# Hybrid layer: gated linear recurrence, state-space scan and convolutional feed-forward

A Trainium2 kernel in Tile, and a series of changes to it. Each change is traced through the code, then its result is given.

The kernel normalises and transposes 1032 tokens (1024 prompt, 8 decode) into split fp32r pairs `hT_hi` and `hT_lo`, and, apart from dt (two matmuls per slice) and `w_down` (four quarters of 258 columns), every projection runs as three matmuls per 128-row slice over three chunks of 344 columns. The state-space part walks eight chunks of 128 tokens per group in `ssd_step`: it adds a masked product within the chunk and a term from the carried state `S[g]`, and `ssm_gate` gates the sum. `head` builds a gated linear recurrence from scores on seven doubling levels, merged into `am` under the `mlev` and `mge8` masks. Both parts go through `mix_d` into `w_out`, a convolutional feed-forward and a final norm. Tags give each tile one of a fixed number of slots, and the tracked reads and writes of each tile order the engines by semaphores.

## The kernel

This version passes the check below.

~~~python
from contextlib import ExitStack
import concourse.bass as bass
import concourse.tile as tile
from concourse import mybir
from concourse._compat import with_exitstack
from concourse.masks import make_identity
F32 = mybir.dt.float32
F32R = mybir.dt.float32r
U8 = mybir.dt.uint8
AF = mybir.ActivationFunctionType
ALU = mybir.AluOpType
PSUM = bass.MemoryType.PSUM
DRAM = bass.MemoryType.DRAM
P = 128
DM = 1024
T = 1024
ND = 8
NT = T + ND
CH = 344
NCH = 3
KT = DM // P
H = 8
SH = 16
CHUNK = 128
NC = T // CHUNK
DFF = 2816
FT = DFF // P
XT = 12
EPS = 1e-6
UW = 1060
RND = 4
NBANK = {"mx": 4, "nx": 1}
HW = NT // 2
QW = HW // 2
TAGS = {"hT": (NT, 16), "big": (1056, 10), "e": (UW, 2), "z": (384, 4), "g": (NT, 1), "s": (HW, 13),
        "d": (HW, 4), "ld": (512, 2)}
OFF_Q, OFF_F, OFF_I, OFF_G = 0, 1024, 2048, 3072
OFF_Z, OFF_X, OFF_DT = 4096, 5120, 6656
@with_exitstack
def hybrid_layer(
    ctx: ExitStack, tc: tile.TileContext,
    x_prompt, x_sample, state_hgrn, state_ssm, state_conv_ssm, state_conv_ffn,
    norm1_w, w_in, hgrn_lb, hgrn_norm_w, ssm_conv_w, ssm_conv_b, ssm_dt_bias,
    ssm_a_log, ssm_d, ssm_norm_w, w_out, norm2_w, w_up, ffn_conv_w, ffn_conv_b,
    w_down, final_norm_w,
    y_prompt, y_sample, hgrn_prompt, hgrn_sample, ssm_prompt, ssm_sample,
    cs_prompt, cs_sample, cf_prompt, cf_sample,
):
    nc = tc.nc
    V, A, G, PE, SP = nc.vector, nc.scalar, nc.gpsimd, nc.tensor, nc.sync
    const = ctx.enter_context(tc.tile_pool(name="const", bufs=1))
    wpool = ctx.enter_context(tc.tile_pool(name="wpool", bufs=2))
    small = ctx.enter_context(tc.tile_pool(name="small", bufs=2))
    psmm = ctx.enter_context(tc.tile_pool(name="psmm", bufs=3, space=PSUM))
    psmx = ctx.enter_context(tc.tile_pool(name="psmx", bufs=5, space=PSUM))
    dram = ctx.enter_context(tc.tile_pool(name="dscr", bufs=1, space=DRAM))
    cnt = [0]
    def nm(s):
        cnt[0] += 1
        return f"{s}_{cnt[0]}"
    work = ctx.enter_context(tc.tile_pool(name="work", bufs=1))
    def tl(tag, name, dt=F32):
        w, n = TAGS[tag]
        return work.tile([P, w], dt, tag=tag, bufs=n, name=nm(name))
    def half(name):
        return tl("s", name)[:, :512]
    def bank(s, tag="mx"):
        return psmx.tile([P, 512], F32, tag=tag, bufs=NBANK[tag], name=nm(s))
    def mm(out, lhsT, rhs, start=True, stop=True):
        PE.matmul(out, lhsT, rhs, start=start, stop=stop)
    xT_d = dram.tile([KT, P, NT], F32, name="xT_d")
    hT_hi = [tl("hT", "hh", F32R) for _ in range(KT)]
    hT_lo = [tl("hT", "hl", F32R) for _ in range(KT)]
    xtm = []
    def load_x(i):
        n = P if i < 8 else ND
        xt = tl("big", "xt")[:, :DM]
        SP.dma_start(xt[:n], x_prompt[0, i * P:(i + 1) * P, :] if i < 8 else x_sample[:, 0, :])
        xtm.append((xt, i * P, n))
    def first_norm(tiles):
        xs = []
        for i in tiles:
            xt, t0, n = xtm[i]
            xn = [half("xn"), half("xn")]
            ss = small.tile([P, 4], F32, tag="ss", bufs=4, name=nm("ss"))
            for i in range(2):
                A.activation(xn[i][:n], xt[:n, i * 512:(i + 1) * 512], AF.Square, accum_out=ss[:n, i:i + 1])
            V.tensor_tensor(ss[:n, 2:3], ss[:n, 0:1], ss[:n, 1:2], op=ALU.add)
            A.activation(ss[:n, 3:4], ss[:n, 2:3], AF.Sqrt, bias=epsc[:n], scale=1.0 / DM)
            V.reciprocal(ss[:n, 3:4], ss[:n, 3:4])
            for i in range(2):
                V.tensor_scalar(xn[i][:n], xt[:n, i * 512:(i + 1) * 512], ss[:n, 3:4], None, op0=ALU.mult)
            xs.append((xn, t0, n))
        c0, c1 = xs[0][1], xs[-1][1] + xs[-1][2]
        for k in range(KT):
            tp = bank("tp")
            for xn, t0, n in xs:
                PE.transpose(tp[:, t0 - c0:t0 - c0 + n], xn[k // 4][:n, (k % 4) * P:(k % 4 + 1) * P], ident[:n, :n])
            A.activation(hT_hi[k][:, c0:c1], tp[:, :c1 - c0], AF.Copy, scale=col("n1", k))
            V.scalar_tensor_tensor(hT_lo[k][:, c0:c1], tp[:, :c1 - c0], col("n1", k),
                                   hT_hi[k][:, c0:c1].bitcast(F32), op0=ALU.mult, op1=ALU.subtract)
    def residual(tiles):
        c0 = xtm[tiles[0]][1]
        c1 = xtm[tiles[-1]][1] + xtm[tiles[-1]][2]
        for k in range(KT):
            tp = bank("xtp")
            for i in tiles:
                xt, t0, n = xtm[i]
                PE.transpose(tp[:, t0 - c0:t0 - c0 + n], xt[:n, k * P:(k + 1) * P], ident[:n, :n])
            xr = tl("z", "xr")[:, :c1 - c0]
            V.tensor_copy(xr, tp[:, :c1 - c0])
            SP.dma_start(xT_d[k, :, c0:c1], xr)
    ident = const.tile([P, P], F32, name="ident")
    make_identity(nc, ident)
    ones = const.tile([P, P], F32, name="ones")
    G.memset(ones, 1.0)
    tri = const.tile([P, P], F32, name="tri")
    G.affine_select(tri, ones, pattern=[[1, P]], compare_op=ALU.is_ge, fill=0.0, base=0, channel_multiplier=-1)
    epsc = const.tile([P, 1], F32, name="epsc")
    G.memset(epsc, EPS)
    def block_lower(dst, src, b):
        G.affine_select(
            dst.rearrange("p (c t) -> p c t", t=b), src.rearrange("p (c t) -> p c t", t=b),
            pattern=[[b, P // b], [0, b]], compare_op=ALU.is_gt, fill=0.0, base=0, channel_multiplier=-1)
    mge8 = const.tile([P, P], F32, name="mge8")
    block_lower(mge8, ones, 8)
    lowf = tl("e", "lowf")[:, :4 * P].rearrange("p (a t) -> p a t", t=P)
    block_lower(lowf[:, 1, :], ones, 1)
    block_lower(lowf[:, 2, :], ones, 2)
    block_lower(lowf[:, 3, :], ones, 4)
    mlev = const.tile([P, 3, P], U8, name="mlev")
    for i in range(3):
        nxt = lowf[:, i + 2, :] if i < 2 else mge8
        V.tensor_tensor(mlev[:, i, :], lowf[:, i + 1, :], nxt, op=ALU.subtract)
    vrows = tl("e", "vrows")[:, :2 * P].rearrange("p (a t) -> p a t", t=P)
    G.memset(vrows, 0.0)
    vlay = {}
    def vec(name, ap2d, half, row):
        n = ap2d.shape[0]
        G.dma_start(vrows[row:row + n, half, :], ap2d)
        vlay[name] = half * P + row
        return row + n
    for i in range(3):
        load_x(i)
    r = vec("n1", norm1_w[0].rearrange("(a b) -> a b", b=P), 0, 0)
    r = vec("lb", hgrn_lb.rearrange("r (a b) -> (r a) b", b=P), 0, r)
    r = vec("cw", ssm_conv_w[0].rearrange("r (a b) -> (r a) b", b=P), 0, r)
    r = vec("cb", ssm_conv_b[0].rearrange("(a b) -> a b", b=P), 0, r)
    r = vec("hn", hgrn_norm_w, 0, r)
    r = vec("sn", ssm_norm_w[0].rearrange("(a b) -> a b", b=P), 0, r)
    r = vec("n2", norm2_w[0].rearrange("(a b) -> a b", b=P), 0, r)
    r = vec("fw", ffn_conv_w[0].rearrange("r (a b) -> (r a) b", b=P), 1, 0)
    r = vec("fb", ffn_conv_b[0].rearrange("(a b) -> a b", b=P), 1, r)
    vps = bank("vps")
    for i in range(2):
        PE.transpose(vps[:, i * P:(i + 1) * P], vrows[:, i, :], ident)
    vcol = const.tile([P, 2 * P], F32, name="vcol")
    V.tensor_copy(vcol, vps[:, :2 * P])
    def col(name, i=0):
        c = vlay[name] + i
        return vcol[:, c:c + 1]
    for i in range(3, 9):
        load_x(i)
    for tiles in ((0, 1, 2), (3, 4, 5), (6, 7, 8)):
        first_norm(tiles)
        residual(tiles)
    def wload(src, kt, m=P):
        ws = wpool.tile([P, KT * P], F32, tag="ws", bufs=2, name=nm("ws"))
        wh = wpool.tile([P, KT * P], F32R, tag="wh", bufs=2, name=nm("wh"))
        wl = wpool.tile([P, KT * P], F32R, tag="wl", bufs=2, name=nm("wl"))
        n = kt * m
        SP.dma_start(ws[:, :n].rearrange("p (k m) -> p k m", m=m), src.rearrange("(k p) m -> p k m", p=P))
        A.copy(wh[:, :n], ws[:, :n])
        V.tensor_tensor(wl[:, :n], ws[:, :n], wh[:, :n].bitcast(F32), op=ALU.subtract)
        return (wh[:, :n].rearrange("p (k m) -> p k m", m=m), wl[:, :n].rearrange("p (k m) -> p k m", m=m))
    def prod(w, m0, m1, hi, lo, cs, s="mm"):
        ps = psmm.tile([P, 512], F32, tag="mm", name=nm(s))
        out = ps[:m1 - m0, :cs.stop - cs.start]
        kt = len(hi)
        for k in range(kt):
            mm(out, w[0][:, k, m0:m1], hi[k][:, cs], start=(k == 0), stop=False)
            mm(out, w[0][:, k, m0:m1], lo[k][:, cs], start=False, stop=False)
            mm(out, w[1][:, k, m0:m1], hi[k][:, cs], start=False, stop=(k == kt - 1))
        return out
    chunks = [slice(c * CH, (c + 1) * CH) for c in range(NCH)]
    def in_tile(off):
        w = wload(w_in[0, :, off:off + P], KT)
        for c, cs in enumerate(chunks):
            yield c, cs, prod(w, 0, P, hT_hi, hT_lo, cs)
    def conv_state(src2d, nrow, ntile, name):
        out = const.tile([P, ntile, nrow], F32, name=name)
        for j0 in range(0, ntile, 4):
            nj = min(4, ntile - j0)
            rt = half("rt")
            SP.dma_start(rt[:nrow, :nj * P], src2d[:, j0 * P:(j0 + nj) * P])
            ps = bank("cst", "nx")
            for j in range(nj):
                PE.transpose(ps[:, j * nrow:(j + 1) * nrow], rt[:nrow, j * P:(j + 1) * P], ident[:nrow, :nrow])
            V.tensor_copy(out[:, j0:j0 + nj, :], ps[:, :nj * nrow].rearrange("p (j r) -> p j r", r=nrow))
        return out
    bufT = conv_state(state_conv_ssm[0].rearrange("b r d -> (b r) d"), 24, XT, "bufT")
    Xg = [[None] * 4 for _ in range(2)]
    BT, CT, S = [None, None], [None, None], [None, None]
    last11 = const.tile([P, XT, 11], F32, name="last11")
    mix_d = dram.tile([16, P, NT], F32, name="mix_d")
    bc_d = dram.tile([4, ND, P], F32, name="bc_d")
    def conv_tail(acc, ext, nw, wname, bname, j, ntile, n):
        V.tensor_scalar(acc[:, :n], ext[:, :n], col(wname, j), col(bname, j), op0=ALU.mult, op1=ALU.add)
        for q in range(1, nw):
            V.scalar_tensor_tensor(acc[:, :n], ext[:, q:q + n], col(wname, q * ntile + j), acc[:, :n],
                                   op0=ALU.mult, op1=ALU.add)
    def xbc_tile(j):
        ext = tl("e", "ext")
        G.memset(ext[:, 0:3], 0.0)
        dreg = ext[:, 3 + T:3 + T + 32].rearrange("p (b r) -> p b r", r=4)
        G.tensor_copy(dreg[:, :, 0:3], bufT[:, j, :].rearrange("p (b r) -> p b r", r=3))
        for c, cs, ps in in_tile(OFF_X + j * P):
            e = min(cs.stop, T)
            A.copy(ext[:, 3 + cs.start:3 + e], ps[:, :e - cs.start])
            if c == 2:
                V.tensor_copy(dreg[:, :, 3:4], ps[:, T - cs.start:].unsqueeze(2))
                V.tensor_copy(last11[:, j, :], ps[:, CH - 11:])
        n = T + 32
        acc = tl("big", "xbc")
        conv_tail(acc, ext, 4, "cw", "cb", j, XT, n)
        A.activation(acc[:, :T], acc[:, :T], AF.Silu)
        A.activation(acc[:, T:NT], acc[:, T + 3:T + 32:4], AF.Silu)
        return acc
    def ssm_in(g):
        BT[g] = xbc_tile(8 + g)
        CT[g] = xbc_tile(10 + g)
        for i in range(4):
            Xg[g][i] = xbc_tile(g * 4 + i)
    ssm_in(0)
    wdt_s = tl("e", "wdt_s")[:, :KT * 16].rearrange("p (k m) -> p k m", m=16)
    wdt = const.tile([P, KT, 32], F32R, name="wdt")
    SP.dma_start(wdt_s, w_in[0, :, OFF_DT:OFF_DT + 16].rearrange("(k p) m -> p k m", p=P))
    A.copy(wdt[:, :, 0:16], wdt_s)
    V.tensor_tensor(wdt[:, :, 16:32], wdt_s, wdt[:, :, 0:16].bitcast(F32), op=ALU.subtract)
    dtr = tl("e", "dtr")
    G.memset(dtr[:, :NT], 0.0)
    for c, cs in enumerate(chunks):
        ps = psmm.tile([P, 512], F32, tag="mm", name=nm("dt"))
        for k in range(KT):
            mm(ps[:32, :CH], wdt[:, k, :], hT_hi[k][:, cs], start=(k == 0), stop=False)
            mm(ps[:32, :CH], wdt[:, k, :], hT_lo[k][:, cs], start=False, stop=(k == KT - 1))
        A.copy(dtr[:32, cs], ps[:32, :CH])
    sel = const.tile([P, 16], F32, name="sel")
    G.memset(sel, 0.0)
    V.tensor_tensor(sel, ident[:, 0:16], ident[:, 16:32], op=ALU.add)
    dps = bank("dps", "nx")
    NDT = 9 * 16
    for i in range(9):
        n = P if i < 8 else ND
        if i == 8:
            V.memset(dps[:, 128:NDT], 0.0)
        mm(dps[:n, i * 16:(i + 1) * 16], dtr[:, i * P:i * P + n], sel)
    bias_bc = const.tile([P, 16], F32, name="bias_bc")
    SP.dma_start(bias_bc, ssm_dt_bias.to_broadcast([P, 16]))
    alog_bc = const.tile([P, 16], F32, name="alog_bc")
    SP.dma_start(alog_bc, ssm_a_log.to_broadcast([P, 16]))
    d_bc = const.tile([P, 8], F32, name="d_bc")
    for h2 in range(2):
        SP.dma_start(d_bc[h2 * 64:(h2 + 1) * 64, :],
                     ssm_d.rearrange("o (j h) -> o h j", h=2)[:, h2, :].to_broadcast([64, 8]))
    def bc16(ap, n):
        return ap.unsqueeze(1).to_broadcast([P, n, 16])
    dt = const.tile([P, NDT], F32, name="dt")
    dt3 = dt.rearrange("p (c h) -> p c h", h=16)
    spx = tl("e", "spx")[:, :4 * NDT].rearrange("p (a t) -> p a t", t=NDT)
    xx, ee, s1, s2 = (spx[:, i, :] for i in range(4))
    V.tensor_tensor(xx.rearrange("p (c h) -> p c h", h=16), dps[:, :NDT].rearrange("p (c h) -> p c h", h=16),
                    bc16(bias_bc, 9), op=ALU.add)
    V.tensor_scalar(ee, xx, -1.0, None, op0=ALU.mult)
    V.tensor_tensor(ee, ee, xx, op=ALU.min)
    A.activation(ee, ee, AF.Exp)
    V.tensor_scalar(s1, ee, 2.0, None, op0=ALU.add)
    V.reciprocal(s1, s1)
    V.tensor_tensor(s1, s1, ee, op=ALU.mult)
    V.tensor_tensor(s2, s1, s1, op=ALU.mult)
    NTERM = 9
    V.tensor_scalar(ee, s2, 2.0 / (2 * NTERM + 1), 2.0 / (2 * NTERM - 1), op0=ALU.mult, op1=ALU.add)
    for i in range(NTERM - 2, -1, -1):
        V.tensor_tensor(ee, ee, s2, op=ALU.mult)
        V.tensor_scalar(ee, ee, 2.0 / (2 * i + 1), None, op0=ALU.add)
    V.tensor_tensor(ee, ee, s1, op=ALU.mult)
    V.scalar_tensor_tensor(dt, xx, 0.0, ee, op0=ALU.max, op1=ALU.add)
    av = const.tile([P, NDT], F32, name="av")
    A.activation(alog_bc, alog_bc, AF.Exp)
    V.tensor_scalar(alog_bc, alog_bc, -1.0, None, op0=ALU.mult)
    V.tensor_tensor(av.rearrange("p (c h) -> p c h", h=16), dt3, bc16(alog_bc, 9), op=ALU.mult)
    cps = bank("cps", "nx")
    mm(cps[:, 0:P], tri, av[:, 0:P])
    mm(cps[:, P:2 * P], ones, av[:, 0:P])
    cst = const.tile([P, P], F32, name="cst")
    V.tensor_copy(cst, cps[:, 0:P])
    dec = const.tile([P, P], F32, name="dec")
    V.tensor_tensor(dec, cps[:, P:2 * P], cst, op=ALU.subtract)
    A.activation(dec, dec, AF.Exp)
    etot = const.tile([P, P], F32, name="etot")
    A.activation(etot, cps[:, P:2 * P], AF.Exp)
    csT_ps = bank("csT", "nx")
    PE.transpose(csT_ps[:, 0:P], cst, ident)
    csT = tl("e", "csT")[:, :2 * P].rearrange("p (a t) -> p a t", t=P)
    A.copy(csT[:, 0, :], csT_ps[:, 0:P])
    A.activation(csT[:, 1, :], csT_ps[:, 0:P], AF.Exp)
    cs_d = dram.tile([2, P, P], F32, name="cs_d")
    for i in range(2):
        SP.dma_start(cs_d[i], csT[:, i, :])
    ddx = const.tile([ND, 2, 16], F32, name="ddx")
    V.tensor_copy(ddx[:, 0, :], dt[:ND, P:NDT])
    A.activation(ddx[:, 1, :], av[:ND, P:NDT], AF.Exp)
    dd_ps = bank("dd", "nx")
    PE.transpose(dd_ps[:32, :ND], ddx.rearrange("p a h -> p (a h)"), ident[:ND, :ND])
    ddT = const.tile([32, ND], F32, name="ddT")
    V.tensor_copy(ddT, dd_ps[:32, :ND])
    dd_d = dram.tile([2, 16, ND], F32, name="dd_d")
    SP.dma_start(dd_d.rearrange("a h b -> (a h) b"), ddT)
    ddb = const.tile([P, 2, 8, ND], F32, name="ddb")
    for a in range(2):
        for h2 in range(2):
            SP.dma_start(ddb[h2 * 64:(h2 + 1) * 64, a],
                         dd_d[a].rearrange("(j h) b -> h j b", h=2)[h2:h2 + 1].to_broadcast([64, 8, ND]))
    def ssd_step(g, c):
        tsl = slice(c * P, (c + 1) * P)
        hc = c * 16 + g * 8
        def b64(t):
            return t[:, hc:hc + 8].unsqueeze(2).to_broadcast([P, 8, 64])
        def h64(t):
            return t.rearrange("p (h q) -> p h q", q=64)
        bg = bank("bg")
        PE.transpose(bg[:, 0:P], BT[g][:, tsl], ident)
        mm(bg[:, P:2 * P], BT[g][:, tsl], CT[g][:, tsl])
        bt = small.tile([P, 2, P], F32, tag="bt", name=nm("bt"))
        A.copy(bt[:, 0, :], bg[:, 0:P])
        V.tensor_tensor(bt[:, 1, :], bg[:, P:2 * P], tri, op=ALU.mult)
        xp = bank("xp")
        for i in range(4):
            PE.transpose(xp[:, i * P:(i + 1) * P], Xg[g][i][:, tsl], ident)
        xdt, xde = half("xdt"), half("xde")
        V.tensor_tensor(h64(xdt), h64(xp), b64(dt), op=ALU.mult)
        G.tensor_tensor(h64(xde), h64(xdt), b64(dec), op=ALU.mult)
        yd = bank("yd")
        for q in range(2):
            csb = half("csb")
            csb3 = csb.rearrange("p (h l) -> p h l", l=P)
            h0 = hc + q * 4
            SP.dma_start(csb, cs_d[0, h0:h0 + 4, :].rearrange("h l -> (h l)").unsqueeze(0).to_broadcast([P, 512]))
            for h in range(4):
                V.tensor_scalar(csb3[:, h, :], csb3[:, h, :], cst[:, h0 + h:h0 + h + 1], 0.0,
                                op0=ALU.subtract, op1=ALU.min)
            A.activation(csb, csb, AF.Exp)
            V.tensor_tensor(csb3, csb3, bt[:, 1:2, :].to_broadcast([P, 4, P]), op=ALU.mult)
            for h in range(4):
                hh = q * 4 + h
                mm(yd[(hh % 2) * 64:(hh % 2) * 64 + 64, (hh // 2) * P:(hh // 2 + 1) * P],
                   xdt[:, hh * 64:(hh + 1) * 64], csb3[:, h, :])
        Xc = [Xg[g][i][:, tsl] for i in range(4)]
        for i in range(4):
            V.scalar_tensor_tensor(Xc[i], Xc[i], d_bc[:, g * 4 + i:g * 4 + i + 1],
                                   yd[:, i * P:(i + 1) * P], op0=ALU.mult, op1=ALU.add)
        if c:
            ecs = half("ecs")
            ecs3 = ecs.rearrange("p (j l) -> p j l", l=P)
            for h2 in range(2):
                SP.dma_start(ecs3[h2 * 64:(h2 + 1) * 64],
                             cs_d[1, hc:hc + 8, :].rearrange("(j h) l -> h j l", h=2)[h2:h2 + 1]
                             .to_broadcast([64, 4, P]))
            yo = bank("yo")
            for i in range(4):
                mm(yo[:, i * P:(i + 1) * P], S[g][:, i * P:(i + 1) * P], CT[g][:, tsl])
            V.tensor_tensor(ecs, yo, ecs, op=ALU.mult)
            for i in range(4):
                G.tensor_tensor(Xc[i], Xc[i], ecs3[:, i, :], op=ALU.add)
        st = bank("st")
        mm(st, bt[:, 0, :], xde)
        if c:
            Sn = half("S")
            G.tensor_tensor(h64(Sn), h64(S[g]), b64(etot), op=ALU.mult)
            V.tensor_tensor(Sn, Sn, st, op=ALU.add)
        else:
            Sn = half("S")
            V.tensor_copy(Sn, st)
        S[g] = Sn
    def ssm_state_out(g):
        ps = bank("sT")
        for i in range(4):
            PE.transpose(ps[:, i * P:(i + 1) * P], S[g][:, i * P:(i + 1) * P], ident)
        so = half("so")
        V.tensor_copy(so, ps)
        SP.dma_start(ssm_prompt[0, 0, g * 8:(g + 1) * 8].rearrange("(i h) p n -> (h p) i n", h=2),
                     so.rearrange("p (i n) -> p i n", n=P))
    def d4(t):
        return t.rearrange("p (b n) -> p b n", n=P)
    def cb(t):
        return t.unsqueeze(2).to_broadcast([P, 4, P])
    def decode_bc(g):
        bcps = bank("bc", "nx")
        for i, src in enumerate((BT[g], CT[g])):
            PE.transpose(bcps[:ND, i * P:(i + 1) * P], src[:, T:NT], ident)
        bcr = small.tile([ND, 2 * P], F32, tag="bcr", bufs=1, name=nm("bcr"))
        V.tensor_copy(bcr, bcps[:ND, :2 * P])
        SP.dma_start(bc_d[2 * g:2 * g + 2].rearrange("i b n -> b i n"), bcr.rearrange("b (i n) -> b i n", n=P))
    def ssm_decode(g):
        for i in range(4):
            j = g * 4 + i
            xdd = small.tile([P, 2, ND], F32, tag="xdd", name=nm("xdd"))
            xdec = Xg[g][i][:, T:NT]
            V.tensor_tensor(xdd[:, 0, :], xdec, ddb[:, 0, j, :], op=ALU.mult)
            for b0 in (0, 4):
                bs = slice(b0, b0 + 4)
                Bb, Cb = tl("d", "Bb")[:, :512], tl("d", "Cb")[:, :512]
                for t_, r in ((Bb, 2 * g), (Cb, 2 * g + 1)):
                    SP.dma_start(t_, bc_d[r, bs].rearrange("b n -> (b n)").unsqueeze(0).to_broadcast([P, 512]))
                Sd = tl("ld", "Sd")
                SP.dma_start(d4(Sd), state_ssm[0, bs, 2 * j:2 * j + 2].rearrange("b h p n -> (h p) b n"))
                G.tensor_tensor(d4(Sd), d4(Sd), cb(ddb[:, 1, j, bs]), op=ALU.mult)
                V.tensor_tensor(d4(Bb), d4(Bb), cb(xdd[:, 0, bs]), op=ALU.mult)
                V.tensor_tensor(Sd, Sd, Bb, op=ALU.add)
                SP.dma_start(ssm_sample[0, bs, 2 * j:2 * j + 2].rearrange("b h p n -> (h p) b n"), d4(Sd))
                G.tensor_tensor(Cb, Sd, Cb, op=ALU.mult)
                V.tensor_reduce(xdd[:, 1, bs], d4(Cb), axis=mybir.AxisListType.X, op=ALU.add)
            V.scalar_tensor_tensor(xdec, xdec, d_bc[:, j:j + 1], xdd[:, 1, :], op0=ALU.mult, op1=ALU.add)
    def rstd_of(dst, ps, n):
        A.activation(dst, ps, AF.Ln, bias=epsc, scale=1.0 / n)
        A.activation(dst, dst, AF.Exp, scale=-0.5)
    def ssm_gate(g):
        acc = tl("g", "gacc")
        for i in range(4):
            j = g * 4 + i
            for c, cs, ps in in_tile(OFF_Z + j * P):
                Y = Xg[g][i][:, cs]
                sz = tl("z", "sz")[:, :CH]
                A.activation(sz, ps, AF.Silu)
                V.tensor_tensor(Y, Y, sz, op=ALU.mult)
                if i == 0:
                    A.activation(acc[:, cs], Y, AF.Square)
                else:
                    A.activation(sz, Y, AF.Square)
                    G.tensor_tensor(acc[:, cs], acc[:, cs], sz, op=ALU.add)
        for c, cs in enumerate(chunks):
            ps = bank("ms", "nx")
            mm(ps[:, :CH], ones, acc[:, cs])
            rstd_of(acc[:, cs], ps[:, :CH], 512)
        for i in range(4):
            j = g * 4 + i
            Y = Xg[g][i][:, :NT]
            V.scalar_tensor_tensor(Y, Y, col("sn", j), acc[:, :NT], op0=ALU.mult, op1=ALU.mult)
            SP.dma_start(mix_d[8 + j], Y)
    def ssm_conv_state():
        for j0 in range(0, XT, 4):
            ps = bank("l11", "nx")
            for j in range(4):
                PE.transpose(ps[:11, j * P:(j + 1) * P], last11[:, j0 + j, :], ident)
            csr = small.tile([16, 512], F32, tag="csr", bufs=1, name=nm("csr"))
            V.tensor_copy(csr[:11, :512], ps[:11, :])
            cl = slice(j0 * P, (j0 + 4) * P)
            SP.dma_start(cs_prompt[0, 0, :, cl], csr[0:3, :512])
            SP.dma_start(cs_sample[0, :, 2, cl], csr[3:11, :512])
        SP.dma_start(cs_sample[0, :, 0:2, :], state_conv_ssm[0, :, 1:3, :])
    def ssd(g):
        for c in range(NC):
            ssd_step(g, c)
        ssm_state_out(g)
    ssd(0)
    decode_bc(0)
    ssm_in(1)
    ssd(1)
    decode_bc(1)
    ssm_decode(0)
    ssm_gate(0)
    lbt = const.tile([P, 4, 8], F32, name="lbt")
    lo0, lo1 = vlay["lb"], vlay["lb"] + 8
    V.tensor_tensor(lbt[:, 0, :], vcol[:, lo0:lo0 + 8], vcol[:, lo1:lo1 + 8], op=ALU.max)
    V.tensor_tensor(lbt[:, 1, :], vcol[:, lo0:lo0 + 8], lbt[:, 0, :], op=ALU.subtract)
    V.tensor_tensor(lbt[:, 2, :], vcol[:, lo1:lo1 + 8], lbt[:, 0, :], op=ALU.subtract)
    A.activation(lbt[:, 1:3, :], lbt[:, 1:3, :], AF.Exp)
    V.tensor_tensor(lbt[:, 3, :], lbt[:, 1, :], lbt[:, 2, :], op=ALU.add)
    V.reciprocal(lbt[:, 3, :], lbt[:, 3, :])
    V.tensor_tensor(lbt[:, 0, :], lbt[:, 1, :], lbt[:, 3, :], op=ALU.mult)
    V.tensor_scalar(lbt[:, 1, :], lbt[:, 0, :], -1.0, 1.0, op0=ALU.mult, op1=ALU.add)
    eye8 = const.tile([P, ND, ND], F32, name="eye8")
    G.memset(eye8, 1.0)
    G.affine_select(eye8, eye8, pattern=[[1, ND], [-1, ND]], compare_op=ALU.is_equal, fill=0.0, base=0,
                    channel_multiplier=0)
    vd_d = dram.tile([H, ND, P], F32, name="vd_d")
    def m4(m):
        return m.unsqueeze(1).to_broadcast([P, 4, P])
    blk = [slice(i * P, (i + 1) * P) for i in range(4)]
    def head(h):
        f, k, q, v, sg = (tl("big", n) for n in ("f", "k", "q", "v", "sg"))
        for c, cs, ps in in_tile(OFF_F + h * P):
            A.activation(f[:, cs], ps, AF.Sigmoid)
        V.tensor_scalar(f[:, :NT], f[:, :NT], lbt[:, 1, h:h + 1], lbt[:, 0, h:h + 1], op0=ALU.mult, op1=ALU.add)
        V.tensor_scalar(k[:, :NT], f[:, :NT], -1.0, 1.0, op0=ALU.mult, op1=ALU.add)
        for c, cs, ps in in_tile(OFF_Q + h * P):
            A.activation(q[:, cs], ps, AF.Silu)
        for c, cs, ps in in_tile(OFF_I + h * P):
            A.copy(v[:, cs], ps)
        dps = bank("vd", "nx")
        PE.transpose(dps[:ND, :P], v[:, T:NT], ident)
        vd = small.tile([ND, P], F32, tag="vd", name=nm("vd"))
        V.tensor_copy(vd, dps[:ND, :P])
        SP.dma_start(vd_d[h], vd)
        qb = small.tile([P, ND, ND], F32, tag="qb", name=nm("qb"))
        V.tensor_tensor(qb, eye8, q[:, T:NT].unsqueeze(2).to_broadcast([P, ND, ND]), op=ALU.mult)
        ops = bank("od", "nx")
        for b0 in (0, 4):
            bs = slice(b0, b0 + 4)
            ds = slice(T + b0, T + b0 + 4)
            Sd, vb = tl("ld", "Sh"), tl("d", "vb")[:, :512]
            SP.dma_start(d4(Sd), state_hgrn[0, bs, h].rearrange("b k v -> k b v"))
            SP.dma_start(vb, vd_d[h, bs].rearrange("b n -> (b n)").unsqueeze(0).to_broadcast([P, 512]))
            G.tensor_tensor(d4(vb), d4(vb), cb(k[:, ds]), op=ALU.mult)
            V.tensor_tensor(d4(Sd), d4(Sd), cb(f[:, ds]), op=ALU.mult)
            G.tensor_tensor(Sd, Sd, vb, op=ALU.add)
            SP.dma_start(hgrn_sample[0, bs, h].rearrange("b k v -> k b v"), d4(Sd))
            for b in range(4):
                mm(ops[:ND, :P], qb[:, b0 + b, :], d4(Sd)[:, b, :], start=(b0 + b == 0), stop=(b0 + b == ND - 1))
        odr = small.tile([ND, P], F32, tag="odr", name=nm("odr"))
        V.tensor_copy(odr, ops[:ND, :P])
        dps = bank("odp", "nx")
        PE.transpose(dps[:, :ND], odr, ident[:ND, :ND])
        od = small.tile([P, 2, ND], F32, tag="dsq", name=nm("od"))
        V.tensor_copy(od[:, 0, :], dps[:, :ND])
        A.activation(od[:, 1, :], dps[:, :ND], AF.Square)
        dps = bank("dms", "nx")
        mm(dps[:, :ND], ones, od[:, 1, :])
        rstd_of(od[:, 1, :], dps[:, :ND], P)
        qh, kh, fh = ([t[:, hf * 512:(hf + 1) * 512] for hf in range(2)] for t in (q, k, f))
        vt, am, tt, ms, kt, SS, sq, big = ([None, None] for _ in range(8))
        for hf in range(2):
            vt[hf] = half("vt")
            ps = bank("vtp")
            for i in range(4):
                PE.transpose(ps[:, blk[i]], v[:, hf * 512 + i * P:hf * 512 + (i + 1) * P], ident)
            A.copy(vt[hf], ps)
        def scores(hf, s):
            ps = bank(s)
            for i in range(4):
                mm(ps[:, blk[i]], kh[hf][:, blk[i]], qh[hf][:, blk[i]])
            return ps
        for hf in range(2):
            am[hf], tt[hf] = half("am"), half("tt")
            ps = scores(hf, "a0")
            V.tensor_tensor(d4(am[hf]), d4(ps), m4(ident), op=ALU.mult)
            V.tensor_tensor(qh[hf], qh[hf], fh[hf], op=ALU.mult)
        Tc, toff = list(fh), 0
        for lv in range(7):
            hh = 1 << lv
            nb = 512 // (2 * hh)
            for hf in range(2):
                if lv < 3:
                    ps = scores(hf, "al")
                    V.copy_predicated(d4(am[hf]), m4(mlev[:, lv, :]), d4(ps))
                elif lv == 3:
                    big[hf] = scores(hf, "a8")
                else:
                    for i in range(4):
                        for b in range(P // (2 * hh)):
                            s0 = b * 2 * hh
                            mm(big[hf][s0:s0 + hh, i * P + s0 + hh:i * P + s0 + 2 * hh],
                               kh[hf][:, i * P + s0:i * P + s0 + hh], qh[hf][:, i * P + s0 + hh:i * P + s0 + 2 * hh])
                    if lv == 6:
                        ms[hf] = half("ms")
                        V.tensor_tensor(d4(ms[hf]), d4(big[hf]), m4(mge8), op=ALU.mult)
                        G.tensor_tensor(am[hf], am[hf], ms[hf], op=ALU.add)
                q4 = qh[hf].rearrange("p (n two h) -> p n two h", two=2, h=hh)
                k4 = kh[hf].rearrange("p (n two h) -> p n two h", two=2, h=hh)
                T3 = Tc[hf].rearrange("p (n two) -> p n two", two=2)
                V.tensor_tensor(k4[:, :, 0, :], k4[:, :, 0, :], T3[:, :, 1:2].to_broadcast([P, nb, hh]), op=ALU.mult)
                V.tensor_tensor(q4[:, :, 1, :], q4[:, :, 1, :], T3[:, :, 0:1].to_broadcast([P, nb, hh]), op=ALU.mult)
                Tn = tt[hf][:, toff:toff + nb]
                V.tensor_tensor(Tn, T3[:, :, 0], T3[:, :, 1], op=ALU.mult)
                Tc[hf] = Tn
            toff += nb
        for hf in range(2):
            kt[hf] = half("kt")
            ps = bank("ktp")
            for i in range(4):
                PE.transpose(ps[:, blk[i]], kh[hf][:, blk[i]], ident)
            A.copy(kt[hf], ps)
        Sprev, before = None, [[], []]
        for hf in range(2):
            SS[hf] = half("SS")
            ps = bank("kv")
            for i in range(4):
                mm(ps[:, blk[i]], kt[hf][:, blk[i]], vt[hf][:, blk[i]])
            for i in range(4):
                before[hf].append(Sprev)
                if Sprev is None:
                    V.tensor_copy(SS[hf][:, blk[i]], ps[:, blk[i]])
                else:
                    V.scalar_tensor_tensor(SS[hf][:, blk[i]], Sprev, Tc[hf][:, i:i + 1], ps[:, blk[i]],
                                           op0=ALU.mult, op1=ALU.add)
                Sprev = SS[hf][:, blk[i]]
        SP.dma_start(hgrn_prompt[0, 0, h], Sprev)
        for c, cs, ps in in_tile(OFF_G + h * P):
            A.activation(sg[:, cs], ps, AF.Silu)
        for hf in range(2):
            oh = sg[:, hf * 512:(hf + 1) * 512]
            ps = bank("o")
            for i in range(4):
                mm(ps[:, blk[i]], vt[hf][:, blk[i]], am[hf][:, blk[i]], stop=before[hf][i] is None)
                if before[hf][i] is not None:
                    mm(ps[:, blk[i]], before[hf][i], qh[hf][:, blk[i]], start=False)
            sq[hf] = half("sq")
            A.activation(sq[hf], ps, AF.Square)
            V.scalar_tensor_tensor(oh, ps, col("hn"), oh, op0=ALU.mult, op1=ALU.mult)
            ps = bank("hms")
            mm(ps, ones, sq[hf])
            rstd_of(sq[hf], ps, P)
            G.tensor_tensor(oh, oh, sq[hf], op=ALU.mult)
        oh = sg[:, T:NT]
        V.scalar_tensor_tensor(oh, od[:, 0, :], col("hn"), oh, op0=ALU.mult, op1=ALU.mult)
        V.tensor_tensor(oh, oh, od[:, 1, :], op=ALU.mult)
        SP.dma_start(mix_d[h], sg[:, :NT])
    for h in range(H):
        head(h)
        if h == 0:
            ssm_decode(1)
            ssm_gate(1)
            ssm_conv_state()
    xT = [None] * KT
    def split(src, hi, lo):
        A.copy(hi, src)
        V.tensor_tensor(lo, src, hi.bitcast(F32), op=ALU.subtract)
    for r0 in (8, 12, 0, 4):
        hi, lo = [], []
        for k in range(4):
            hi.append(tl("hT", "mh", F32R))
            lo.append(tl("hT", "ml", F32R))
        for c, cs in enumerate(chunks):
            for k in range(4):
                mt = tl("z", "mt")[:, :CH]
                SP.dma_start(mt, mix_d[r0 + k, :, cs])
                split(mt, hi[k][:, cs], lo[k][:, cs])
        for m in range(0, KT, 2):
            w = wload(w_out[0, r0 * P:(r0 + 4) * P, m * P:(m + 2) * P], 4, 2 * P)
            for mm_ in range(2):
                if r0 == 8:
                    xT[m + mm_] = tl("big", "x1")
                    SP.dma_start(xT[m + mm_][:, :NT], xT_d[m + mm_])
                for c, cs in enumerate(chunks):
                    ps = prod(w, mm_ * P, (mm_ + 1) * P, hi, lo, cs)
                    V.tensor_tensor(xT[m + mm_][:, cs], xT[m + mm_][:, cs], ps, op=ALU.add)
    rst = tl("g", "n2r")
    u_hi, u_lo = [], []
    for k in range(KT):
        hi, lo = tl("hT", "uh", F32R), tl("hT", "ul", F32R)
        for c, cs in enumerate(chunks):
            A.activation(hi[:, cs], xT[k][:, cs], AF.Copy, scale=col("n2", k))
            V.scalar_tensor_tensor(lo[:, cs], xT[k][:, cs], col("n2", k), hi[:, cs].bitcast(F32),
                                   op0=ALU.mult, op1=ALU.subtract)
            if k == 0:
                A.activation(rst[:, cs], xT[k][:, cs], AF.Square)
            else:
                sq = tl("z", "n2sq")[:, :CH]
                A.activation(sq, xT[k][:, cs], AF.Square)
                G.tensor_tensor(rst[:, cs], rst[:, cs], sq, op=ALU.add)
        u_hi.append(hi)
        u_lo.append(lo)
    for c, cs in enumerate(chunks):
        ps = bank("n2ms", "nx")
        mm(ps[:, :CH], ones, rst[:, cs])
        rstd_of(rst[:, cs], ps[:, :CH], DM)
    fbufT = conv_state(state_conv_ffn[0].rearrange("b r d -> (b r) d"), 16, FT, "fbufT")
    last10 = const.tile([P, FT, 10], F32, name="last10")
    def ff_tile(j):
        ext = tl("e", "fext")
        G.memset(ext[:, 0:2], 0.0)
        dreg = ext[:, 2 + T:2 + T + 24].rearrange("p (b r) -> p b r", r=3)
        G.tensor_copy(dreg[:, :, 0:2], fbufT[:, j, :].rearrange("p (b r) -> p b r", r=2))
        w = wload(w_up[0, :, j * P:(j + 1) * P], KT)
        for c, cs in enumerate(chunks):
            ps = prod(w, 0, P, u_hi, u_lo, cs)
            e = min(cs.stop, T)
            V.tensor_tensor(ext[:, 2 + cs.start:2 + e], ps[:, :e - cs.start], rst[:, cs.start:e], op=ALU.mult)
            if c == 2:
                V.tensor_tensor(dreg[:, :, 2:3], ps[:, T - cs.start:].unsqueeze(2), rst[:, T:NT].unsqueeze(2),
                                op=ALU.mult)
                V.tensor_tensor(last10[:, j, :], ps[:, CH - 10:], rst[:, NT - 10:NT], op=ALU.mult)
        n = T + 24
        cacc = tl("e", "fcv")
        conv_tail(cacc, ext, 3, "fw", "fb", j, FT, n)
        A.activation(ext[:, :T], cacc[:, :T], AF.Silu)
        A.activation(ext[:, T:NT], cacc[:, T + 2:T + 24:3], AF.Silu)
        G.tensor_tensor(ext[:, :NT], ext[:, :NT], rst[:, :NT], op=ALU.mult)
        w = wload(w_up[0, :, DFF + j * P:DFF + (j + 1) * P], KT)
        for c, cs in enumerate(chunks):
            ps = prod(w, 0, P, u_hi, u_lo, cs)
            V.tensor_tensor(ext[:, cs], ext[:, cs], ps, op=ALU.mult)
        tags = ["d"] if j % RND == RND - 1 else ["s"]
        act = []
        for i in range(2):
            hi, lo = tl(tags[0], "ah", F32R), tl(tags[0], "al", F32R)
            split(ext[:, i * HW:(i + 1) * HW], hi, lo)
            act.append((hi, lo))
        return act
    quarters = [slice(c * QW, (c + 1) * QW) for c in range(4)]
    def down(w, kt, msl, acts, c):
        ps = psmm.tile([P, 512], F32, tag="mm", name=nm("dn"))[:, :QW]
        qs = slice((c % 2) * QW, (c % 2 + 1) * QW)
        for k in range(kt):
            hi, lo = acts[k][c // 2]
            wh, wl = w(k)
            mm(ps, wh[:, msl], hi[:, qs], start=(k == 0), stop=False)
            mm(ps, wh[:, msl], lo[:, qs], start=False, stop=False)
            mm(ps, wl[:, msl], hi[:, qs], start=False, stop=(k == kt - 1))
        return ps
    for r0 in range(0, FT, RND):
        nk = min(RND, FT - r0)
        acts = [ff_tile(r0 + i) for i in range(nk)]
        rows = slice(r0 * P, (r0 + nk) * P)
        if r0 + nk < FT:
            for m in range(0, KT, 2):
                wh, wl = wload(w_down[0, rows, m * P:(m + 2) * P], nk, 2 * P)
                for i in range(2):
                    for c, cs in enumerate(quarters):
                        ps = down(lambda k: (wh[:, k, :], wl[:, k, :]), nk, slice(i * P, (i + 1) * P), acts, c)
                        V.tensor_tensor(xT[m + i][:, cs], xT[m + i][:, cs], ps, op=ALU.add)
    for j0 in range(0, FT, 4):
        nj = min(4, FT - j0)
        ps = bank("l10", "nx")
        for j in range(nj):
            PE.transpose(ps[:10, j * P:(j + 1) * P], last10[:, j0 + j, :], ident)
        cfr = small.tile([16, 512], F32, tag="csr", bufs=1, name=nm("cfr"))
        V.tensor_copy(cfr[:10, :nj * P], ps[:10, :nj * P])
        cl = slice(j0 * P, (j0 + nj) * P)
        SP.dma_start(cf_prompt[0, 0, :, cl], cfr[0:2, :nj * P])
        SP.dma_start(cf_sample[0, :, 1, cl], cfr[2:10, :nj * P])
    SP.dma_start(cf_sample[0, :, 0, :], state_conv_ffn[0, :, 1, :])
    fw = tl("big", "fw")
    SP.dma_start(fw[:, :DM], final_norm_w.unsqueeze(0).to_broadcast([P, DM]))
    wd = []
    for k in range(nk):
        ws = wpool.tile([P, KT * P], F32, tag="ws", bufs=2, name=nm("ws"))
        SP.dma_start(ws, w_down[0, (FT - nk + k) * P:(FT - nk + k + 1) * P, :])
        hi, lo = tl("hT", "wdh", F32R), tl("hT", "wdl", F32R)
        split(ws, hi[:, :DM], lo[:, :DM])
        wd.append((hi, lo))
    t0 = 0
    for c, cs in enumerate(quarters):
        for m in range(KT):
            ps = down(lambda k: wd[k], nk, slice(m * P, (m + 1) * P), acts, c)
            V.tensor_tensor(xT[m][:, cs], xT[m][:, cs], ps, op=ALU.add)
        while t0 < NT and min(t0 + P, NT) <= cs.stop:
            n = min(P, NT - t0)
            tb = [bank("fin"), bank("fin")]
            ss = small.tile([P, 4], F32, tag="ss", bufs=4, name=nm("fss"))
            ot = tl("e", "ot")[:, :DM]
            for k in range(KT):
                PE.transpose(tb[k // 4][:n, blk[k % 4]], xT[k][:, t0:t0 + n], ident)
            for i in range(2):
                A.activation(ot[:n, i * 512:(i + 1) * 512], tb[i][:n, :], AF.Square, accum_out=ss[:n, i:i + 1])
            V.tensor_tensor(ss[:n, 2:3], ss[:n, 0:1], ss[:n, 1:2], op=ALU.add)
            A.activation(ss[:n, 3:4], ss[:n, 2:3], AF.Sqrt, bias=epsc[:n], scale=1.0 / DM)
            V.reciprocal(ss[:n, 3:4], ss[:n, 3:4])
            for i in range(2):
                V.scalar_tensor_tensor(ot[:n, i * 512:(i + 1) * 512], tb[i][:n, :], ss[:n, 3:4],
                                       fw[:n, i * 512:(i + 1) * 512], op0=ALU.mult, op1=ALU.mult)
            SP.dma_start(y_prompt[0, t0:t0 + n, :] if t0 < T else y_sample[:, 0, :], ot[:n])
            t0 += n
_INS = ['x_prompt', 'x_sample', 'state_hgrn', 'state_ssm', 'state_conv_ssm', 'state_conv_ffn',
        'norm1_w', 'w_in', 'hgrn_lb', 'hgrn_norm_w', 'ssm_conv_w', 'ssm_conv_b', 'ssm_dt_bias',
        'ssm_a_log', 'ssm_d', 'ssm_norm_w', 'w_out', 'norm2_w', 'w_up', 'ffn_conv_w', 'ffn_conv_b',
        'w_down', 'final_norm_w']
_OUTS = [(1, 1024, 1024), (8, 1, 1024), (1, 1, 8, 128, 128), (1, 8, 8, 128, 128), (1, 1, 16, 64, 128),
         (1, 8, 16, 64, 128), (1, 1, 3, 1536), (1, 8, 3, 1536), (1, 1, 2, 2816), (1, 8, 2, 2816)]
def kernel(**inputs):
    import numpy as _np
    import concourse.bacc as _bacc
    import concourse.tile as _tile
    from concourse import mybir as _mybir
    from concourse.bass_utils import run_bass_kernel_spmd as _run
    nc = _bacc.Bacc("TRN2", target_bir_lowering=False, num_devices=1)
    arrays, args = {}, []
    for name in _INS:
        a = _np.ascontiguousarray(inputs[name])
        arrays[f"in_{name}_dram"] = a
        args.append(nc.dram_tensor(f"in_{name}_dram", a.shape, _mybir.dt.from_np(a.dtype), kind="ExternalInput").ap())
    for i, shape in enumerate(_OUTS):
        args.append(nc.dram_tensor(f"out_{i}_dram", shape, _mybir.dt.float32, kind="ExternalOutput").ap())
    with _tile.TileContext(nc) as tc:
        hybrid_layer(tc, *args)
    r = _run(nc, [arrays], core_ids=[0])
    return tuple(r.results[0][f"out_{i}_dram"] for i in range(len(_OUTS)))
~~~

## The check

Each version is built for the chip and then run in the instruction-level simulator with its race detector on. The run must end, and the outputs must be finite and agree with the reference within bounds. A version can fail by a data race (a PSUM bank conflict among them), a semaphore race, a deadlock, NaN or inf, wrong values, a read of memory that it has not written, or a refusal by the build. The simulator fills memory that was never written with NaN and refuses most reads of bytes that still belong to an earlier tile. Tile gives a tile its slot at its first write; tiles of one tag take their slots in the order in which the code first writes them, while other ready work may be reordered; a deadlock over slots is found when the kernel is built.

## Change 1, to the kernel above

~~~diff
--- before.py
+++ after.py
@@ -370,8 +370,6 @@
             for i in range(4):
                 mm(yo[:, i * P:(i + 1) * P], S[g][:, i * P:(i + 1) * P], CT[g][:, tsl])
             V.tensor_tensor(ecs, yo, ecs, op=ALU.mult)
-            for i in range(4):
-                G.tensor_tensor(Xc[i], Xc[i], ecs3[:, i, :], op=ALU.add)
         st = bank("st")
         mm(st, bt[:, 0, :], xde)
         if c:
@@ -422,8 +420,8 @@
                 V.tensor_reduce(xdd[:, 1, bs], d4(Cb), axis=mybir.AxisListType.X, op=ALU.add)
             V.scalar_tensor_tensor(xdec, xdec, d_bc[:, j:j + 1], xdd[:, 1, :], op0=ALU.mult, op1=ALU.add)
     def rstd_of(dst, ps, n):
-        A.activation(dst, ps, AF.Ln, bias=epsc, scale=1.0 / n)
-        A.activation(dst, dst, AF.Exp, scale=-0.5)
+        A.activation(dst, ps, AF.Sqrt, bias=epsc, scale=1.0 / n)
+        V.reciprocal(dst, dst)
     def ssm_gate(g):
         acc = tl("g", "gacc")
         for i in range(4):
~~~

The change removes the G.tensor_tensor loop that added ecs3 into Xc in ssd_step, and computes rstd_of with a Sqrt activation followed by V.reciprocal in place of Ln and Exp. Two things are to be checked: whether Xg[g] holds the carried-state term yo times ecs for every chunk after the first when ssm_gate reads it, and whether rstd_of leaves the reciprocal root of the mean plus EPS in dst.

In `ssd_step` each `Xc[i]` is a view of `Xg[g][i][:, tsl]`. Inside the call it is now written only by the `V.scalar_tensor_tensor` that adds `yd` to `Xc[i]` times `d_bc`, and `yd` sums over the 128 tokens of the same chunk alone. The state of earlier chunks enters through `yo`, and `V.tensor_tensor(ecs, yo, ecs, op=ALU.mult)` leaves the product in `ecs`, a tile local to the call whose last use is that line. `ssm_gate` reads `Xg[g][i][:, cs]`, so for c = 1 to 7, tokens 128 to 1023 of both groups, the carried-state term is missing.

In `rstd_of` the Sqrt takes `ps` times 1/n plus `epsc`, which is at least 1e-6, and `V.reciprocal(dst, dst)` inverts it in place. That is the same function as before, so this place holds.

The loss runs through `mix_d[8 + j]` and `w_out` into `xT`, and `y_prompt` gets wrong values. `S[g]` is still built from `etot` and `st`, and the columns from T to NT get their state in `ssm_decode`, so the recurrent states and the sample rows stay right; `cf_prompt`, taken from tokens 1022 and 1023, carries a share of the error.

Verdict: it gives wrong values.

Result: the version gave wrong values.

~~~text
output 0 (1, 1024, 1024): relative error 2.333e-02 (under 2e-2 is asked for); farthest at (0, 518, 68): 0.24963440001010895 for -1.8733410835266113
output 1 (8, 1, 1024): relative error 2.872e-06 (under 2e-2 is asked for); farthest at (2, 0, 690): 0.19649890065193176 for 0.19645947217941284
output 2 (1, 1, 8, 128, 128): relative error 1.351e-06 (under 2e-2 is asked for); farthest at (0, 0, 4, 75, 14): 1.2861896753311157 for 1.286195158958435
output 3 (1, 8, 8, 128, 128): relative error 1.220e-06 (under 2e-2 is asked for); farthest at (0, 7, 3, 43, 125): -0.7512228488922119 for -0.7512317299842834
output 4 (1, 1, 16, 64, 128): relative error 6.606e-06 (under 2e-2 is asked for); farthest at (0, 0, 5, 8, 118): 0.5562120079994202 for 0.5562192797660828
[cut]
~~~

## Change 2, to the kernel above

~~~diff
--- before.py
+++ after.py
@@ -122,16 +122,12 @@
         G.affine_select(
             dst.rearrange("p (c t) -> p c t", t=b), src.rearrange("p (c t) -> p c t", t=b),
             pattern=[[b, P // b], [0, b]], compare_op=ALU.is_gt, fill=0.0, base=0, channel_multiplier=-1)
-    mge8 = const.tile([P, P], F32, name="mge8")
-    block_lower(mge8, ones, 8)
     lowf = tl("e", "lowf")[:, :4 * P].rearrange("p (a t) -> p a t", t=P)
-    block_lower(lowf[:, 1, :], ones, 1)
-    block_lower(lowf[:, 2, :], ones, 2)
-    block_lower(lowf[:, 3, :], ones, 4)
-    mlev = const.tile([P, 3, P], U8, name="mlev")
-    for i in range(3):
-        nxt = lowf[:, i + 2, :] if i < 2 else mge8
-        V.tensor_tensor(mlev[:, i, :], lowf[:, i + 1, :], nxt, op=ALU.subtract)
+    for i in range(4):
+        block_lower(lowf[:, i, :], ones, 1 << i)
+    mlev = const.tile([P, 4, P], U8, name="mlev")
+    V.tensor_tensor(mlev[:, :3, :], lowf[:, :3, :], lowf[:, 1:, :], op=ALU.subtract)
+    V.tensor_copy(mlev[:, 3, :], lowf[:, 3, :])
     vrows = tl("e", "vrows")[:, :2 * P].rearrange("p (a t) -> p a t", t=P)
     G.memset(vrows, 0.0)
     vlay = {}
@@ -294,6 +290,8 @@
     mm(cps[:, P:2 * P], ones, av[:, 0:P])
     cst = const.tile([P, P], F32, name="cst")
     V.tensor_copy(cst, cps[:, 0:P])
+    cneg = const.tile([P, P], F32, name="cneg")
+    V.tensor_scalar(cneg, cst, -1.0, None, op0=ALU.mult)
     dec = const.tile([P, P], F32, name="dec")
     V.tensor_tensor(dec, cps[:, P:2 * P], cst, op=ALU.subtract)
     A.activation(dec, dec, AF.Exp)
@@ -422,8 +420,8 @@
                 V.tensor_reduce(xdd[:, 1, bs], d4(Cb), axis=mybir.AxisListType.X, op=ALU.add)
             V.scalar_tensor_tensor(xdec, xdec, d_bc[:, j:j + 1], xdd[:, 1, :], op0=ALU.mult, op1=ALU.add)
     def rstd_of(dst, ps, n):
-        A.activation(dst, ps, AF.Ln, bias=epsc, scale=1.0 / n)
-        A.activation(dst, dst, AF.Exp, scale=-0.5)
+        A.activation(dst, ps, AF.Sqrt, bias=epsc, scale=1.0 / n)
+        V.reciprocal(dst, dst)
     def ssm_gate(g):
         acc = tl("g", "gacc")
         for i in range(4):
@@ -528,13 +526,15 @@
         mm(dps[:, :ND], ones, od[:, 1, :])
         rstd_of(od[:, 1, :], dps[:, :ND], P)
         qh, kh, fh = ([t[:, hf * 512:(hf + 1) * 512] for hf in range(2)] for t in (q, k, f))
-        vt, am, tt, ms, kt, SS, sq, big = ([None, None] for _ in range(8))
+        vt, am, tt, kt, SS, sq, big = ([None, None] for _ in range(7))
         for hf in range(2):
             vt[hf] = half("vt")
             ps = bank("vtp")
             for i in range(4):
                 PE.transpose(ps[:, blk[i]], v[:, hf * 512 + i * P:hf * 512 + (i + 1) * P], ident)
             A.copy(vt[hf], ps)
+        def second(t, hh):
+            return t.rearrange("p (n two h) -> p n two h", two=2, h=hh)[:, :, 1, :]
         def scores(hf, s):
             ps = bank(s)
             for i in range(4):
@@ -551,8 +551,12 @@
             nb = 512 // (2 * hh)
             for hf in range(2):
                 if lv < 3:
-                    ps = scores(hf, "al")
-                    V.copy_predicated(d4(am[hf]), m4(mlev[:, lv, :]), d4(ps))
+                    ps = bank("al")[:, :256].rearrange("p (i n h) -> p i n h", i=4, h=hh)
+                    for i in range(4):
+                        mm(ps[:, i], kh[hf][:, blk[i]], second(qh[hf][:, blk[i]], hh))
+                    mk = second(mlev[:, lv, :], hh).unsqueeze(1).to_broadcast([P, 4, 64 // hh, hh])
+                    amv = am[hf].rearrange("p (i n two h) -> p i n two h", i=4, two=2, h=hh)[:, :, :, 1, :]
+                    V.copy_predicated(amv, mk, ps)
                 elif lv == 3:
                     big[hf] = scores(hf, "a8")
                 else:
@@ -562,9 +566,7 @@
                             mm(big[hf][s0:s0 + hh, i * P + s0 + hh:i * P + s0 + 2 * hh],
                                kh[hf][:, i * P + s0:i * P + s0 + hh], qh[hf][:, i * P + s0 + hh:i * P + s0 + 2 * hh])
                     if lv == 6:
-                        ms[hf] = half("ms")
-                        V.tensor_tensor(d4(ms[hf]), d4(big[hf]), m4(mge8), op=ALU.mult)
-                        G.tensor_tensor(am[hf], am[hf], ms[hf], op=ALU.add)
+                        V.copy_predicated(d4(am[hf]), m4(mlev[:, 3, :]), d4(big[hf]))
                 q4 = qh[hf].rearrange("p (n two h) -> p n two h", two=2, h=hh)
                 k4 = kh[hf].rearrange("p (n two h) -> p n two h", two=2, h=hh)
                 T3 = Tc[hf].rearrange("p (n two) -> p n two", two=2)
~~~

The change folds mge8 into a four-level mlev, computes only second-half score columns below level three, merges big by copy_predicated, adds cneg and rewrites rstd_of with Sqrt and V.reciprocal. Two things are to be checked: whether every nonzero of mlev[:, lv, :] lies in columns that second selects, with ps, mk and amv aligned, and whether big holds written, correct scores wherever mlev[:, 3, :] is nonzero.

`block_lower` keeps a one where b times floor(t / b) exceeds p, so `lowf[:, i, :]` marks rows p that lie before the block of 2^i columns holding t. If t is in the first half of a block of 2·hh columns, both levels start at the same column and their difference is zero. In the second half it is one for the hh rows of the first half. `second` selects those columns: 64 // hh groups of hh, 64 per block. `ps`, `mk` and `amv` all run over i, n, h, and the four matmuls write all 256 columns that are read.

`scores(hf, "a8")` writes all 512 columns of `big[hf]` on 128 partitions. Levels 4, 5 and 6 then overwrite 4, 2 and 1 rectangles per block, each with `qh` and `kh` scaled for that level. `mlev[:, 3, :]` is one where p precedes the 8-column block of t. Pairs meeting in 16 columns come from level 3, and wider ones from the later writes. `am` is zero there, because `ident` and levels 0 to 2 stay inside 8-column blocks, so copying equals adding.

Verdict: it passes the check.

Result: the version passed the check.

## Change 3, on top of change 2

~~~diff
--- before.py
+++ after.py
@@ -344,10 +344,9 @@
             csb3 = csb.rearrange("p (h l) -> p h l", l=P)
             h0 = hc + q * 4
             SP.dma_start(csb, cs_d[0, h0:h0 + 4, :].rearrange("h l -> (h l)").unsqueeze(0).to_broadcast([P, 512]))
+            V.tensor_tensor(csb3, csb3, cst[:, h0:h0 + 4].unsqueeze(2).to_broadcast([P, 4, P]), op=ALU.min)
             for h in range(4):
-                V.tensor_scalar(csb3[:, h, :], csb3[:, h, :], cst[:, h0 + h:h0 + h + 1], 0.0,
-                                op0=ALU.subtract, op1=ALU.min)
-            A.activation(csb, csb, AF.Exp)
+                A.activation(csb3[:, h, :], csb3[:, h, :], AF.Exp, bias=cneg[:, h0 + h:h0 + h + 1])
             V.tensor_tensor(csb3, csb3, bt[:, 1:2, :].to_broadcast([P, 4, P]), op=ALU.mult)
             for h in range(4):
                 hh = q * 4 + h
@@ -502,7 +501,7 @@
         SP.dma_start(vd_d[h], vd)
         qb = small.tile([P, ND, ND], F32, tag="qb", name=nm("qb"))
         V.tensor_tensor(qb, eye8, q[:, T:NT].unsqueeze(2).to_broadcast([P, ND, ND]), op=ALU.mult)
-        ops = bank("od", "nx")
+        Sds = []
         for b0 in (0, 4):
             bs = slice(b0, b0 + 4)
             ds = slice(T + b0, T + b0 + 4)
@@ -513,18 +512,7 @@
             V.tensor_tensor(d4(Sd), d4(Sd), cb(f[:, ds]), op=ALU.mult)
             G.tensor_tensor(Sd, Sd, vb, op=ALU.add)
             SP.dma_start(hgrn_sample[0, bs, h].rearrange("b k v -> k b v"), d4(Sd))
-            for b in range(4):
-                mm(ops[:ND, :P], qb[:, b0 + b, :], d4(Sd)[:, b, :], start=(b0 + b == 0), stop=(b0 + b == ND - 1))
-        odr = small.tile([ND, P], F32, tag="odr", name=nm("odr"))
-        V.tensor_copy(odr, ops[:ND, :P])
-        dps = bank("odp", "nx")
-        PE.transpose(dps[:, :ND], odr, ident[:ND, :ND])
-        od = small.tile([P, 2, ND], F32, tag="dsq", name=nm("od"))
-        V.tensor_copy(od[:, 0, :], dps[:, :ND])
-        A.activation(od[:, 1, :], dps[:, :ND], AF.Square)
-        dps = bank("dms", "nx")
-        mm(dps[:, :ND], ones, od[:, 1, :])
-        rstd_of(od[:, 1, :], dps[:, :ND], P)
+            Sds.append(d4(Sd))
         qh, kh, fh = ([t[:, hf * 512:(hf + 1) * 512] for hf in range(2)] for t in (q, k, f))
         vt, am, tt, kt, SS, sq, big = ([None, None] for _ in range(7))
         for hf in range(2):
@@ -551,12 +539,8 @@
             nb = 512 // (2 * hh)
             for hf in range(2):
                 if lv < 3:
-                    ps = bank("al")[:, :256].rearrange("p (i n h) -> p i n h", i=4, h=hh)
-                    for i in range(4):
-                        mm(ps[:, i], kh[hf][:, blk[i]], second(qh[hf][:, blk[i]], hh))
-                    mk = second(mlev[:, lv, :], hh).unsqueeze(1).to_broadcast([P, 4, 64 // hh, hh])
-                    amv = am[hf].rearrange("p (i n two h) -> p i n two h", i=4, two=2, h=hh)[:, :, :, 1, :]
-                    V.copy_predicated(amv, mk, ps)
+                    ps = scores(hf, "al")
+                    V.copy_predicated(d4(am[hf]), m4(mlev[:, lv, :]), d4(ps))
                 elif lv == 3:
                     big[hf] = scores(hf, "a8")
                 else:
@@ -597,6 +581,19 @@
                                            op0=ALU.mult, op1=ALU.add)
                 Sprev = SS[hf][:, blk[i]]
         SP.dma_start(hgrn_prompt[0, 0, h], Sprev)
+        ops = bank("od", "nx")
+        for b in range(ND):
+            mm(ops[:ND, :P], qb[:, b, :], Sds[b // 4][:, b % 4, :], start=(b == 0), stop=(b == ND - 1))
+        odr = small.tile([ND, P], F32, tag="odr", name=nm("odr"))
+        V.tensor_copy(odr, ops[:ND, :P])
+        dps = bank("odp", "nx")
+        PE.transpose(dps[:, :ND], odr, ident[:ND, :ND])
+        od = small.tile([P, 2, ND], F32, tag="dsq", name=nm("od"))
+        V.tensor_copy(od[:, 0, :], dps[:, :ND])
+        A.activation(od[:, 1, :], dps[:, :ND], AF.Square)
+        dps = bank("dms", "nx")
+        mm(dps[:, :ND], ones, od[:, 1, :])
+        rstd_of(od[:, 1, :], dps[:, :ND], P)
         for c, cs, ps in in_tile(OFF_G + h * P):
             A.activation(sg[:, cs], ps, AF.Silu)
         for hf in range(2):
~~~

The change clamps csb3 against cst before per-head Exp with bias cneg, restores full-width scores below level three, and moves the decode matmuls and od normalisation in head after the hgrn_prompt store. Two things are to be checked: whether both Sds tiles keep their "ld" slots until the late matmuls read them without a slot deadlock, and whether csb3 equals the exponential of the clamped difference for each head.

Tag "ld" has 2 slots, and one `head` call first-writes two `Sd` tiles, for b0 = 0 and 4. Both stay held until the eight late matmuls. The lines between them take "d", "s" and "mx" slots and no "ld" slot, and the next "ld" tile is first written after this head's matmuls in code order. `ops`, the "odp" bank and the "dms" bank share the single "nx" slot in turn: `ops` ends at the copy to `odr`, "odp" at the Square, "dms" at `rstd_of`. Each wait points at an earlier line, so no circle closes, and `od` is complete before `sg[:, T:NT]` uses it.

`csb3[p, h, l]` is loaded as the running sum at token l for column h0 + h, and the broadcast `cst[:, h0:h0 + 4]` supplies the sum at token p. The min takes the lesser, and Exp adds `cneg`, the exact negation. The page "ScalarE: Activation LUTs" of the Trainium skill gives this affine as one fused multiply-add, so the argument is min(difference, 0). The full-width scores are masked by `mlev[:, lv, :]`, which is zero outside level lv.

Verdict: it passes the check.

Result: the version passed the check.

## Change 4, to the kernel above

~~~diff
--- before.py
+++ after.py
@@ -294,6 +294,8 @@
     mm(cps[:, P:2 * P], ones, av[:, 0:P])
     cst = const.tile([P, P], F32, name="cst")
     V.tensor_copy(cst, cps[:, 0:P])
+    cneg = const.tile([P, P], F32, name="cneg")
+    V.tensor_scalar(cneg, cst, -1.0, None, op0=ALU.mult)
     dec = const.tile([P, P], F32, name="dec")
     V.tensor_tensor(dec, cps[:, P:2 * P], cst, op=ALU.subtract)
     A.activation(dec, dec, AF.Exp)
@@ -346,10 +348,9 @@
             csb3 = csb.rearrange("p (h l) -> p h l", l=P)
             h0 = hc + q * 4
             SP.dma_start(csb, cs_d[0, h0:h0 + 4, :].rearrange("h l -> (h l)").unsqueeze(0).to_broadcast([P, 512]))
+            V.tensor_tensor(csb3, csb3, cst[:, h0:h0 + 4].unsqueeze(2).to_broadcast([P, 4, P]), op=ALU.min)
             for h in range(4):
-                V.tensor_scalar(csb3[:, h, :], csb3[:, h, :], cst[:, h0 + h:h0 + h + 1], 0.0,
-                                op0=ALU.subtract, op1=ALU.min)
-            A.activation(csb, csb, AF.Exp)
+                A.activation(csb3[:, h, :], csb3[:, h, :], AF.Exp, bias=cneg[:, h0 + h:h0 + h + 1])
             V.tensor_tensor(csb3, csb3, bt[:, 1:2, :].to_broadcast([P, 4, P]), op=ALU.mult)
             for h in range(4):
                 hh = q * 4 + h
@@ -422,8 +423,8 @@
                 V.tensor_reduce(xdd[:, 1, bs], d4(Cb), axis=mybir.AxisListType.X, op=ALU.add)
             V.scalar_tensor_tensor(xdec, xdec, d_bc[:, j:j + 1], xdd[:, 1, :], op0=ALU.mult, op1=ALU.add)
     def rstd_of(dst, ps, n):
-        A.activation(dst, ps, AF.Ln, bias=epsc, scale=1.0 / n)
-        A.activation(dst, dst, AF.Exp, scale=-0.5)
+        A.activation(dst, ps, AF.Sqrt, bias=epsc, scale=1.0 / n)
+        V.reciprocal(dst, dst)
     def ssm_gate(g):
         acc = tl("g", "gacc")
         for i in range(4):
~~~

The change adds cneg, clamps csb3 by a min against broadcast cst before a per-head Exp with bias cneg, and computes rstd_of by Sqrt and V.reciprocal. Two things are to be checked: whether min with cst followed by bias cneg gives the exponential of the same clamped difference for each head, and whether the const pool still fits in SBUF beside the other pools with cneg added.

Row p of `csb3[:, h, :]` holds the running sum at each token l for column h0 + h, taken from `cs_d[0]`, the transpose of `cst`. `cst[:, h0:h0 + 4].unsqueeze(2)` stretches the sum at token p over the 128 entries of the same block. After the min, Exp adds `cneg[:, h0 + h:h0 + h + 1]`, the exact negation of that column. The argument is therefore min(cs[l], cs[p]) minus cs[p], which is the difference clamped at zero, and the result lies between 0 and 1. The largest h0 + h is 112 + 8 + 4 + 3 = 127, inside `cneg`.

Per partition, with slots rounded up to 32 bytes, the work tags take 166,528 bytes, `wpool` 24,576, `small` 8,064 and `const` 12,480. `cneg` adds 128 fp32, or 512 bytes, for a total of 212,160. The SBUF page of the Trainium skill gives about 208 KiB usable, 212,992 bytes, so the pools fit.

`rstd_of` takes the root of a value of at least 1e-6 and inverts it in place, the same function as the Ln and Exp pair.

Verdict: it passes the check.

Result: the version passed the check.

## Change 5, on top of change 3

~~~diff
--- before.py
+++ after.py
@@ -539,8 +539,12 @@
             nb = 512 // (2 * hh)
             for hf in range(2):
                 if lv < 3:
-                    ps = scores(hf, "al")
-                    V.copy_predicated(d4(am[hf]), m4(mlev[:, lv, :]), d4(ps))
+                    ps = bank("al")[:, :256].rearrange("p (i n h) -> p i n h", i=4, h=hh)
+                    for i in range(4):
+                        mm(ps[:, i], kh[hf][:, blk[i]], second(qh[hf][:, blk[i]], hh))
+                    mk = second(mlev[:, lv, :], hh).unsqueeze(1).to_broadcast([P, 4, 64 // hh, hh])
+                    amv = am[hf].rearrange("p (i n two h) -> p i n two h", i=4, two=2, h=hh)[:, :, :, 1, :]
+                    V.copy_predicated(amv, mk, ps)
                 elif lv == 3:
                     big[hf] = scores(hf, "a8")
                 else:
~~~

The change replaces full-width scores for levels below three by matmuls over the second-half columns of qh into a 256-column view of the "al" bank, merged into am by a strided copy_predicated. Two things are to be checked: whether the matmul output ps[:, i] and its strided rhs enumerate columns in the same order, and whether mk and amv select exactly the entries the full mlev mask selected.

`second(qh[hf][:, blk[i]], hh)` walks 64 // hh groups with a step of 2·hh columns and takes the hh columns of each second half. `ps[:, i]` walks the same number of groups with a step of hh. Both go group first and then h, so output column n·hh + h holds the score of block column n·2hh + hh + h. At hh = 2, outputs 0, 1, 2, 3 belong to columns 2, 3, 6, 7. Four blocks of 64 fill the 256 columns of the view, and each is written before the copy reads it.

`mlev[:, lv, :]` is `lowf` at level lv minus `lowf` at level lv + 1. A column in a first half has one and the same block start at both levels, so it is zero on all 128 rows. Every one of the mask lies in a column that `second` keeps. `mk` repeats these 64 columns for four blocks, and `amv` addresses i·128 + n·2hh + hh + h in `am`, the columns whose scores stand in `ps`. The entries copied are those of the full mask. `second` is defined in `head` ahead of the loop.

Verdict: it passes the check.

Result: the version passed the check.

## Change 6, on top of change 2

~~~diff
--- before.py
+++ after.py
@@ -344,10 +344,9 @@
             csb3 = csb.rearrange("p (h l) -> p h l", l=P)
             h0 = hc + q * 4
             SP.dma_start(csb, cs_d[0, h0:h0 + 4, :].rearrange("h l -> (h l)").unsqueeze(0).to_broadcast([P, 512]))
+            V.tensor_tensor(csb3, csb3, cst[:, h0:h0 + 4].unsqueeze(2).to_broadcast([P, 4, P]), op=ALU.min)
             for h in range(4):
-                V.tensor_scalar(csb3[:, h, :], csb3[:, h, :], cst[:, h0 + h:h0 + h + 1], 0.0,
-                                op0=ALU.subtract, op1=ALU.min)
-            A.activation(csb, csb, AF.Exp)
+                A.activation(csb3[:, h, :], csb3[:, h, :], AF.Exp, bias=cneg[:, h0 + h:h0 + h + 1])
             V.tensor_tensor(csb3, csb3, bt[:, 1:2, :].to_broadcast([P, 4, P]), op=ALU.mult)
             for h in range(4):
                 hh = q * 4 + h
@@ -526,7 +525,7 @@
         mm(dps[:, :ND], ones, od[:, 1, :])
         rstd_of(od[:, 1, :], dps[:, :ND], P)
         qh, kh, fh = ([t[:, hf * 512:(hf + 1) * 512] for hf in range(2)] for t in (q, k, f))
-        vt, am, tt, kt, SS, sq, big = ([None, None] for _ in range(7))
+        vt, am, tt, ms, kt, SS, sq, big = ([None, None] for _ in range(8))
         for hf in range(2):
             vt[hf] = half("vt")
             ps = bank("vtp")
~~~

The change clamps csb3 by one min against broadcast cst, then applies Exp per head with bias cneg, and restores an ms entry to the list initialisation in head. Two things are to be checked: whether the broadcast cst slice and the cneg column refer to the same head and row for every csb3 block, and whether the names and the list count in head's unpacking agree with their later uses.

`h0` is c·16 + g·8 + q·4. The DMA fills block h of row p with `cs_d[0, h0 + h, :]`, which is column h0 + h of `cst` laid out along l. `cst[:, h0:h0 + 4].unsqueeze(2).to_broadcast([P, 4, P])` sets against block h the one value at row p of column h0 + h. `cneg[:, h0 + h:h0 + h + 1]` is a per-partition bias from the same row and column, negated. Exp therefore receives min(cs[l], cs[p]) - cs[p], never above zero. The mask product follows on all four blocks, ordered after the four activations because it reads the bytes that they write.

The unpacking in `head` names `vt, am, tt, ms, kt, SS, sq, big`, eight names, and the generator runs over `range(8)`, so each gets its own two-element list. The later lines index `vt`, `am`, `tt`, `kt`, `SS`, `sq` and `big` by hf. At level 6 the merge is `V.copy_predicated(d4(am[hf]), m4(mlev[:, 3, :]), d4(big[hf]))`, which uses no `ms` tile, so the extra list takes no "s" slot.

Verdict: it passes the check.

Result: the version passed the check.
